# A change to a kernel

A Trainium2 kernel in Tile. Each change is traced through the code before it is run; then its result is given, and at the end why.

## The inputs

From the reference program:

~~~python
D_MODEL = 1024
BATCH = 1
SEQ = 2048
DEPTH = 1
PLE_DIM = 256
EXPAND = 2
D_MIX = EXPAND * D_MODEL
GLA_WIDTH = D_MIX // 2
GLA_HEADS = 4
GLA_KEY_WIDTH = GLA_WIDTH // 2
GLA_HEAD_K = GLA_KEY_WIDTH // GLA_HEADS
GLA_HEAD_V = GLA_WIDTH // GLA_HEADS
GLA_GATE_RANK = 16
GLA_GATE_NORMALIZER = 16.0
GLA_CHUNK = 64
SSD_WIDTH = D_MIX - GLA_WIDTH
SSD_HEAD_DIM = 64
SSD_HEADS = SSD_WIDTH // SSD_HEAD_DIM
SSD_GROUPS = 2
SSD_HEADS_PER_GROUP = SSD_HEADS // SSD_GROUPS
SSD_STATE = 128
SSD_CONV = 4
SSD_CHUNK = 64
SSD_CONV_DIM = SSD_WIDTH + 2 * SSD_GROUPS * SSD_STATE
EPS = 1e-6
SPLIT_SIZES = (GLA_KEY_WIDTH, GLA_KEY_WIDTH, GLA_WIDTH, GLA_WIDTH, GLA_GATE_RANK, SSD_WIDTH, SSD_CONV_DIM, SSD_HEADS)
D_IN_PROJ = sum(SPLIT_SIZES)
kernel_name = 'hymba_gla_ssd_hybrid_block'
_first_inputs = setup_inputs
_narrow_inputs = setup_inputs
~~~

The reference program's inputs, by name, type and shape:

~~~text
x: float32 [1, 2048, 1024]
p: float32 [1, 1, 2048, 256]
norm_w: float32 [1, 1024]
w_in: float32 [1, 1024, 5664]
gla_gate_up: float32 [1, 16, 512]
gla_gate_b: float32 [1, 512]
gla_norm_w: float32 [1, 256]
conv_w: float32 [1, 4, 1536]
conv_b: float32 [1, 1536]
dt_bias: float32 [1, 16]
a_log: float32 [1, 16]
d_skip: float32 [1, 16]
ssd_norm_w: float32 [1, 1024]
w_out: float32 [1, 2048, 1024]
w_pe: float32 [1, 256, 1024]
w_pe_gate: float32 [1, 1024, 1024]
pe_norm_w: float32 [1, 1024]
final_norm_w: float32 [1024]
~~~

## The kernel

This version passes the check below. Parts that the changes do not touch are left out, as marked.

~~~python
from contextlib import ExitStack
import concourse.bass as bass
from concourse import mybir
from concourse._compat import with_exitstack
F32 = mybir.dt.float32
F32R = mybir.dt.float32r
BF16 = mybir.dt.bfloat16
I32 = mybir.dt.int32
AF = mybir.ActivationFunctionType
ALU = mybir.AluOpType
PSUM = bass.MemoryType.PSUM
DRAM = bass.MemoryType.DRAM
P = 128
D = 1024
KT = D // P
TB = 512
NT = TB // P
EPS = 1e-6
GH = 4
SCALE_K = P ** -0.5
C_NW, C_PW, C_FW, C_SW, C_GW, C_D, C_CW, C_CB, C_DTB, C_AL = 0, 8, 16, 24, 32, 34, 42, 90, 102, 118
C_N = 134
M_ID, M_TRI, M_ONE, M_N = 0, 128, 256, 384
SB = {"tmp": 4, "wraw": 2, "whi": 4, "wlo": 4, "rb": 1, "urb": 1, "v": 1, "amh": 1, "bc": 2, "sg": 1, "qm": 2, "km": 2, "kn": 1, "st": 2,
      "bt": 1, "ctl": 1, "xs": 1, "cb": 1, "bn": 1, "xd": 2, "xh": 1, "ec": 1, "em": 3, "sq": 1, "lrT": 1}
T_B, T_C, T_XS, T_Z, T_Q, T_K = 0, 2, 4, 12, 20, 24
@with_exitstack
def hybrid_kernel(ctx, tc, x_nat, x_t, p_t, w_t, w_n0, w_n, w_o, w_g, w_p, prm, gup, cst, out):
    nc = tc.nc
    mm = nc.tensor.matmul
    act = nc.scalar.activation
    tt = nc.vector.tensor_tensor
    stt = nc.vector.scalar_tensor_tensor
    NB = x_t.shape[0]
    const = ctx.enter_context(tc.tile_pool(name="const", bufs=1))
    state = ctx.enter_context(tc.tile_pool(name="state", bufs=1))
    big = ctx.enter_context(tc.tile_pool(name="big", bufs=1))
    wp = ctx.enter_context(tc.tile_pool(name="wp", bufs=2))
    sb = ctx.enter_context(tc.tile_pool(name="sb", bufs=2))
    sm = ctx.enter_context(tc.tile_pool(name="sm", bufs=2))
    psd = ctx.enter_context(tc.tile_pool(name="psd", bufs=4, space=PSUM))
    pss = ctx.enter_context(tc.tile_pool(name="pss", bufs=4, space=PSUM))
    dr = ctx.enter_context(tc.tile_pool(name="dr", bufs=2, space=DRAM))
    cf = const.tile([P, M_N], F32, name="cf")
    pr = const.tile([P, C_N], F32, name="pr")
    nc.sync.dma_start(out=pr, in_=prm)
    ht0 = big.tile([P, KT, TB], F32, name="ht", tag="ht")
    raw0 = wp.tile([P, 1152], F32, name="wraw", tag="wraw", bufs=SB["wraw"])
    nc.sync.dma_start(out=ht0[:, 0, :], in_=x_t[0, :, 0, :])
    nc.sync.dma_start(out=raw0[:, 0:576], in_=w_n0[0, :, 0:576])
    nc.sync.dma_start(out=ht0[:, 1, :], in_=x_t[0, :, 1, :])
    nc.sync.dma_start(out=ht0[:, 2, :], in_=x_t[0, :, 2, :])
    nc.sync.dma_start(out=raw0[:, 576:1152], in_=w_n0[0, :, 576:1152])
    nc.sync.dma_start(out=ht0[:, 3, :], in_=x_t[0, :, 3, :])
    ident = cf[:, M_ID:M_ID + P]
    tri = cf[:, M_TRI:M_TRI + P]
    ones = cf[:, M_ONE:M_ONE + P]
    rst = const.tile([P, TB], BF16, name="rst")
    maski = const.tile([P, P], I32, name="maski")
    eps1 = const.tile([P, 1], F32, name="eps1")
    nc.vector.memset(eps1, EPS)
    eps4 = const.tile([P, 1], F32, name="eps4")
    nc.vector.memset(eps4, 4.0 * EPS)
    aneg = const.tile([P, 16], F32, name="aneg")
    act(out=aneg[:, 0:1], in_=eps1, func=AF.Exp)
    hcw = const.tile([P, 60], F32, name="hcw")
    hgw = const.tile([P, 2], F32, name="hgw")
    gst = const.tile([P, 512], F32R, name="gst")
    def late_consts():
        nc.gpsimd.memset(rst, 1.0)
        nc.gpsimd.memset(rst.rearrange("p (a b) -> p a b", b=P)[:, :, 0:1], 0.0)
        nc.vector.tensor_copy(out=maski, in_=tri)
        nc.vector.tensor_scalar_mul(out=hcw, in0=pr[:, C_CW:C_CW + 60], scalar1=0.5)
        nc.vector.tensor_scalar_mul(out=hgw, in0=pr[:, C_GW:C_GW + 2], scalar1=0.5)
        graw = sb.tile([P, 512], F32, name="graw", tag="tmp", bufs=SB["tmp"])
        nc.sync.dma_start(out=graw, in_=gup)
        nc.scalar.copy(out=gst, in_=graw)
        for r in (32, 96):
            tt(out=gst[r:r + 32], in0=graw[r:r + 32], in1=gst[r:r + 32].bitcast(F32), op=ALU.subtract)
    def first_loads():
        for k in range(4, KT):
            nc.sync.dma_start(out=ht0[:, k, :], in_=x_t[0, :, k, :])
    halo = state.tile([P, 12, 3], F32, name="halo")
    gT = []
    for h in range(GH):
        t = state.tile([P, 256], F32, name=f"gT{h}")
        nc.gpsimd.memset(t, 0.0)
        gT.append(t)
    sS = []
    for g in range(2):
        t = state.tile([P, 512], F32, name=f"sS{g}")
        nc.gpsimd.memset(t, 0.0)
        sS.append(t)
    gD = []
    for h in range(GH):
        t = sm.tile([P, NT + 1], F32, name="gD", tag=f"gD{h}", bufs=2)
        nc.gpsimd.memset(t, 0.0)
        gD.append(t)
    LAST_TAGS = {KT - 4: ("qm", "km", "qm", "km"), KT - 3: ("em", "em", "em", "amh")}
    plan = []
    for b in range(NB):
        def natural(src):
            plan.extend((src[i], 1152 if src is w_n0 else 1024, None) for i in range(2))
        def tseq(lst, tags=None):
            plan.extend((s, 1024, tags) for s in lst)
        def oseq(q):
            plan.extend((w_o[q, i], 1024, None) for i in range(4))
        natural(w_n0)
        if b == 0:
            natural(w_n[0])
        tseq([w_t[T_B], w_t[T_C]] + [w_t[T_XS + i] for i in range(2)])
        if b:
            natural(w_n[0])
        tseq([w_t[T_XS + i] for i in range(2, 4)])
        tseq([w_t[T_Q], w_t[T_K], w_t[T_Q + 1], w_t[T_K + 1]])
        tseq([w_t[T_Z + i] for i in range(4)])
        natural(w_n[1])
        natural(w_n[2])
        tseq([w_t[T_B + 1], w_t[T_C + 1]])
        oseq(2)
        tseq([w_t[T_XS + 4 + i] for i in range(2)])
        natural(w_n[3])
        tseq([w_t[T_XS + 4 + i] for i in range(2, 4)])
        natural(w_n[4])
        tseq([w_t[T_Q + 2], w_t[T_K + 2]])
        oseq(0)
        natural(w_n[5])
        natural(w_n[6])
        tseq([w_t[T_Q + 3], w_t[T_K + 3]])
        tseq([w_t[T_Z + 4 + i] for i in range(4)])
        oseq(1)
        oseq(3)
        for i in range(8):
            if i % 4 == 0:
                tseq([w_p[i // 4]])
            tseq([w_g[i]], LAST_TAGS.get(i) if b == NB - 1 else None)
    ready = []
    cursor = [0]
    def prep_w(raw=None):
        if cursor[0] == len(plan):
            return
        src, n, tags = plan[cursor[0]]
        cursor[0] += 1
        if raw is None:
            raw = wp.tile([P, n], F32, name="wraw", tag="wraw", bufs=SB["wraw"])
            nc.sync.dma_start(out=raw, in_=src)
        res = []
        hn = n // 2
        for i in range(2):
            pool, th, tl = (sb, tags[2 * i], tags[2 * i + 1]) if tags else (wp, "whi", "wlo")
            hi = pool.tile([P, hn], F32R, name="whi", tag=th, bufs=SB[th])
            lo = pool.tile([P, hn], F32R, name="wlo", tag=tl, bufs=SB[tl])
            s = raw[:, i * hn:(i + 1) * hn]
            nc.scalar.copy(out=hi, in_=s)
            tt(out=lo, in0=s, in1=hi.bitcast(F32), op=ALU.subtract)
            res.append((hi, lo))
        ready.append(res)
    def take_w():
        while len(ready) < 2 and cursor[0] < len(plan):
            prep_w()
        return ready.pop(0)
    side = []
    def step():
        for g in list(side):
            try:
                next(g)
            except StopIteration:
                side.remove(g)
    def drain(g):
        while g in side:
            step()
    def dense_t(rhi, rlo, n=TB, wt=None):
        ps = psd.tile([P, TB], F32, name="psd")[:, 0:n]
        wt = wt or take_w()
        for i in range(2):
            hi, lo = wt[i]
            for kk in range(4):
                k = 4 * i + kk
                sl = slice(kk * P, (kk + 1) * P)
                mm(out=ps, lhsT=hi[:, sl], rhs=rhi(k), start=(k == 0), stop=False)
                mm(out=ps, lhsT=hi[:, sl], rhs=rlo(k), start=False, stop=False)
                mm(out=ps, lhsT=lo[:, sl], rhs=rhi(k), start=False, stop=(k == KT - 1))
        return ps
    def dense_n(n, ug):
        per = 2 if n == 256 else 1
        banks = [psd.tile([P, TB], F32, name="psd") for _ in range(NT // per)]
        outs = [banks[t // per][:, (t % per) * n:(t % per + 1) * n] for t in range(NT)]
        for i in range(2):
            wt = take_w()
            for t in range(NT):
                for kk in range(4):
                    k = 4 * i + kk
                    hi, lo = wt[kk // 2]
                    sl = slice((kk % 2) * n, (kk % 2 + 1) * n)
                    ts = slice(t * P, (t + 1) * P)
                    first = k == 0 and t % per == 0
                    last = k == KT - 1
                    mm(out=outs[t], lhsT=ug(0, k)[:, ts], rhs=hi[:, sl], start=first, stop=False,
                       skip_group_check=True)
                    mm(out=outs[t], lhsT=ug(0, k)[:, ts], rhs=lo[:, sl], start=False, stop=False,
                       skip_group_check=True)
                    mm(out=outs[t], lhsT=ug(1, k)[:, ts], rhs=hi[:, sl], start=False, stop=last,
                       skip_group_check=True)
            if i == 0:
                step()
        return banks, outs
    def rsqrt_tiny(s, n, scale, eps):
        ms = sm.tile([P, n], F32, name="ms", tag="ms")
        nc.vector.tensor_scalar(out=ms, in0=s, scalar1=scale, scalar2=eps, op0=ALU.mult, op1=ALU.add)
        y = sm.tile([P, n], F32, name="yy", tag="yy")
        sh = sm.tile([P, n], I32, name="sh", tag="sh")
        nc.vector.tensor_scalar(out=sh, in0=ms.bitcast(I32), scalar1=1, scalar2=None,
                                op0=ALU.logical_shift_right)
        nc.vector.tensor_scalar(out=y.bitcast(I32), in0=sh, scalar1=-1, scalar2=0x5F3759DF,
                                op0=ALU.mult, op1=ALU.add)
        q = sm.tile([P, n], F32, name="qq", tag="qq")
        c = 0.375 ** 0.5
        tt(out=q, in0=y, in1=y, op=ALU.mult)
# ... lines 219 to 221 left out
        tt(out=q, in0=y, in1=y, op=ALU.mult)
        stt(out=q, in0=q, scalar=-0.5, in1=ms, op0=ALU.mult, op1=ALU.mult)
        stt(out=y, in0=q, scalar=1.5, in1=y, op0=ALU.add, op1=ALU.mult)
        return y
    def rstd_ln(ps, scale, eps_ap, n=TB, tag="rb"):
        ms = sb.tile([P, n], F32, name="rms", tag="tmp", bufs=SB["tmp"])
        act(out=ms, in_=ps, func=AF.Identity, scale=scale, bias=eps_ap)
        y = sb.tile([P, n], F32, name="rbc", tag=tag, bufs=SB[tag])
        act(out=y, in_=ms, func=AF.Ln)
        act(out=y, in_=y, func=AF.Exp, scale=-0.5)
        q = sb.tile([P, n], F32, name="rq", tag="tmp", bufs=SB["tmp"])
        act(out=q, in_=y, func=AF.Square)
        stt(out=q, in0=q, scalar=-0.5, in1=ms, op0=ALU.mult, op1=ALU.mult)
        stt(out=y, in0=q, scalar=1.5, in1=y, op0=ALU.add, op1=ALU.mult)
        return y
    def sum_bc(*parts, n=TB):
        ps = pss.tile([P, TB], F32, name="pss")[:, 0:n]
        for i, a in enumerate(parts):
            mm(out=ps, lhsT=ones, rhs=a, start=(i == 0), stop=(i == len(parts) - 1))
        return ps
    def rstd_tok(parts, scale, eps, n=TB):
        nt = n // P
        ps = pss.tile([P, TB], F32, name="pss")
        for i, a in enumerate(parts):
            for t in range(nt):
                mm(out=ps[:, t:t + 1], lhsT=a[:, t * P:(t + 1) * P], rhs=ones[:, 0:1],
                   start=(i == 0 and t == 0), stop=(i == len(parts) - 1), skip_group_check=True)
        return rsqrt_tiny(ps[:, 0:nt], nt, scale, eps)
    def bcast_tok(rs, nt=NT):
        dg = sb.tile([P, nt, P], F32, name="dg", tag="tmp", bufs=SB["tmp"])
        for t in range(nt):
            nc.vector.tensor_scalar_mul(out=dg[:, t, :], in0=ident, scalar1=rs[:, t:t + 1])
        return sum_bc(dg.rearrange("p a b -> p (a b)"), n=nt * P)
    class SumSq:
        def __init__(self, eng=None, tag="sq"):
            self.acc = None
            self.tag = tag
            self.eng = eng or nc.gpsimd
        def add(self, src, cs=slice(0, TB), last=False):
            if self.acc is None:
                self.acc = sb.tile([P, TB], F32, name="sq0", tag=self.tag, bufs=SB[self.tag])
                act(out=self.acc, in_=src, func=AF.Square)
                return
            sq = sb.tile([P, cs.stop - cs.start], F32, name="sqt", tag="tmp", bufs=SB["tmp"])
            act(out=sq, in_=src, func=AF.Square)
            if last:
                return (self.acc[:, cs], sq)
            self.eng.tensor_tensor(out=self.acc[:, cs], in0=self.acc[:, cs], in1=sq, op=ALU.add)
    def u_scale_steps(b, res):
        hs = sm.tile([P, 2, NT], F32, name="uss", tag="uss")
        for t in range(NT):
            r = slice(b * TB + t * P, b * TB + (t + 1) * P)
            xn = [sb.tile([P, D // 2], F32, name="xn", tag="bc", bufs=SB["bc"]) for _ in range(2)]
            for i in range(2):
                nc.sync.dma_start(out=xn[i], in_=x_nat[r, i * (D // 2):(i + 1) * (D // 2)])
            yield
            for i in range(2):
                act(out=xn[i], in_=xn[i], func=AF.Square, accum_out=hs[:, i, t:t + 1])
        ss = sm.tile([P, NT], F32, name="us", tag="us")
        tt(out=ss, in0=hs[:, 0], in1=hs[:, 1], op=ALU.add)
# ... lines 282 to 284 left out
        rb = sb.tile([P, TB], F32, name="urb", tag="urb", bufs=SB["urb"])
        nc.scalar.copy(out=rb, in_=ps)
        res.append(rb)
    def u_steps(b, rb, res, src=None):
        u = big.tile([P, 2, KT, TB], F32R, name="u", tag="u")
        res.append(u)
        for k in range(KT):
            xp = sb.tile([P, TB], F32, name="xp", tag="tmp", bufs=SB["tmp"])
            if src is None:
                nc.sync.dma_start(out=xp, in_=x_t[b, :, k, :])
            stt(out=xp, in0=xp if src is None else src[:, k, :], scalar=pr[:, C_NW + k:C_NW + k + 1], in1=rb, op0=ALU.mult, op1=ALU.mult)
            nc.scalar.copy(out=u[:, 0, k, :], in_=xp)
            eng = nc.gpsimd if src is None or k % 2 else nc.vector
            eng.tensor_tensor(out=u[:, 1, k, :], in0=xp, in1=u[:, 0, k, :].bitcast(F32), op=ALU.subtract)
            yield
    corr = []
    def halo_corr():
        w = hcw[:, 0:48].rearrange("p (c j) -> p c j", j=4)
        c = sm.tile([P, 12, 3], F32, name="corr", tag="corr", bufs=1)
        q = sm.tile([P, 12, 2], F32, name="corq", tag="corq", bufs=1)
        mul = nc.gpsimd.tensor_tensor
        mul(out=c, in0=halo, in1=w[:, :, 0:1].broadcast_to([P, 12, 3]), op=ALU.mult)
        for j in (1, 2):
            n = 3 - j
            mul(out=q[:, :, 0:n], in0=halo[:, :, j:3], in1=w[:, :, j:j + 1].broadcast_to([P, 12, n]), op=ALU.mult)
            mul(out=c[:, :, 0:n], in0=c[:, :, 0:n], in1=q[:, :, 0:n], op=ALU.add)
        corr[:] = [c]
    def conv_silu(ps, cc, dst):
        acc = sb.tile([P, TB], F32, name="acc", tag="tmp", bufs=SB["tmp"])
# ... lines 314 to 322 left out
        th = sb.tile([P, TB], F32, name="th", tag="tmp", bufs=SB["tmp"])
        act(out=th, in_=acc, func=AF.Tanh)
        stt(out=dst, in0=th, scalar=1.0, in1=acc, op0=ALU.add, op1=ALU.mult)
    def lr_steps(lrn, lrT, dtr, cx):
        lps = pss.tile([P, TB], F32, name="pss")
        for t in range(NT):
            nc.tensor.transpose(out=lps[:, t * P:(t + 1) * P], in_=lrn[:, t].rearrange("p a b -> p (a b)"),
                                identity=ident)
        nc.scalar.copy(out=lrT, in_=lps)
        tt(out=lrT[64:128], in0=lps[64:128], in1=lrT[64:128].bitcast(F32), op=ALU.subtract)
        NS = NT * 16
        flat = lambda a: a.rearrange("p a b -> p (a b)")
        dtf = flat(dtr)
        wk = sb.tile([P, 5, NS], F32, name="wk", tag="tmp", bufs=SB["tmp"])
# ... lines 337 to 341 left out
        tt(out=s1, in0=e, in1=r, op=ALU.mult)
        tt(out=s2, in0=s1, in1=s1, op=ALU.mult)
# ... lines 344 to 347 left out
        dt = sm.tile([P, NT, 16], F32, name="dt", tag="dt", bufs=1)
        stt(out=flat(dt), in0=dtf, scalar=0.0, in1=po, op0=ALU.max, op1=ALU.add)
        dta = sm.tile([P, NT, 16], F32, name="dta", tag="dta", bufs=1)
        tt(out=dta, in0=dt, in1=aneg.unsqueeze(1).broadcast_to([P, NT, 16]), op=ALU.mult)
# ... lines 352 to 356 left out
        cps = pss.tile([P, TB], F32, name="pss")
        mm(out=cps[:, 0:NS], lhsT=tri, rhs=flat(dta), start=True, stop=True)
        mm(out=cps[:, NS:2 * NS], lhsT=ones, rhs=flat(dta), start=True, stop=True)
        tps = pss.tile([P, TB], F32, name="pss")
        for t in range(NT):
            mm(out=tps[0:16, t * P:(t + 1) * P], lhsT=dta[:, t, :], rhs=tri, start=True, stop=True)
        ct = sb.tile([P, TB], F32, name="ct", tag="tmp", bufs=SB["tmp"])
        nc.vector.tensor_copy(out=ct[0:16], in_=tps[0:16])
        ect = sb.tile([P, TB], F32, name="ect", tag="tmp", bufs=SB["tmp"])
        act(out=ect[0:16], in_=tps[0:16], func=AF.Exp)
        cd = dr.tile([NT, 16, P], F32, name="cd")
        nc.gpsimd.dma_start(out=cd.rearrange("t h i -> h t i"), in_=ct[0:16].rearrange("h (t i) -> h t i", i=P))
        ecd = dr.tile([NT, 16, P], F32, name="ecd")
        nc.gpsimd.dma_start(out=ecd.rearrange("t h i -> h t i"), in_=ect[0:16].rearrange("h (t i) -> h t i", i=P))
        cum = sm.tile([P, NT, 16], F32, name="cum", tag="cum", bufs=1)
        nc.vector.tensor_copy(out=flat(cum), in_=cps[:, 0:NS])
        elast = sm.tile([P, NT, 16], F32, name="elast", tag="elast", bufs=1)
        act(out=flat(elast), in_=cps[:, NS:2 * NS], func=AF.Exp)
        dte = sm.tile([P, NT, 16], F32, name="dte", tag="dte", bufs=1)
        tt(out=flat(dte), in0=cps[:, NS:2 * NS], in1=flat(cum), op=ALU.subtract)
        act(out=flat(dte), in_=flat(dte), func=AF.Exp)
        cx.update(dt=dt, cum=cum, elast=elast, dte=dte, cd=cd, ecd=ecd)
    def loga_steps(lrT, heads, bcs):
        for h in heads:
            gps = pss.tile([P, TB], F32, name="pss")
            mm(out=gps, lhsT=gst[:, h * P:(h + 1) * P], rhs=lrT, start=True, stop=True)
            e = sb.tile([P, TB], F32, name="ge", tag="tmp", bufs=SB["tmp"])
            act(out=e, in_=gps, func=AF.Abs)
            act(out=e, in_=e, func=AF.Exp, scale=-1.0)
            act(out=e, in_=e, func=AF.Ln, bias=1.0)
            stt(out=e, in0=gps, scalar=0.0, in1=e, op0=ALU.min, op1=ALU.subtract)
            bc = sb.tile([P, NT, P], F32, name="bc", tag="bc", bufs=SB["bc"])
            nc.vector.tensor_tensor_scan(out=bc.rearrange("p a b -> p (a b)"), data0=rst, data1=e,
                                         initial=0.0, op0=ALU.mult, op1=ALU.add)
            bcs[h] = bc
        yield
    def gla_decay(h, bc):
        b63 = sm.tile([P, NT], F32, name="b63", tag="b63")
        nc.vector.tensor_copy(out=b63, in_=bc[:, :, 63])
        gd = sm.tile([P, NT + 1], F32, name="gD", tag=f"gD{h}", bufs=2)
        nc.vector.tensor_copy(out=gd[:, 0:1], in_=gD[h][:, NT:NT + 1])
        tt(out=gd[:, 1:NT + 1], in0=bc[:, :, P - 1], in1=b63, op=ALU.subtract)
        gD[h] = gd
        fs = sm.tile([P, NT], F32, name="fs", tag="fs")
        tt(out=fs, in0=gd[:, 0:NT], in1=b63, op=ALU.add)
        act(out=fs, in_=fs, func=AF.Exp, scale=1.0 / 16)
        tt(out=bc, in0=bc, in1=b63.unsqueeze(2).broadcast_to([P, NT, P]), op=ALU.subtract)
        qm = sb.tile([P, NT, P], F32, name="qm", tag="qm", bufs=SB["qm"])
        km = sb.tile([P, NT, P], F32, name="km", tag="km", bufs=SB["km"])
        act(out=qm, in_=bc, func=AF.Exp, scale=1.0 / 16)
        act(out=km, in_=bc, func=AF.Exp, scale=-1.0 / 16)
        return fs, qm, km
    def split3(ps, a, v, t, stop):
        mm(out=ps, lhsT=a[:, 0, t, :], rhs=v[:, 0, t, :], start=True, stop=False)
        mm(out=ps, lhsT=a[:, 0, t, :], rhs=v[:, 1, t, :], start=False, stop=False)
        mm(out=ps, lhsT=a[:, 1, t, :], rhs=v[:, 0, t, :], start=False, stop=stop)
    def gla_steps(h, v, sg, fs, qm, km, mq):
        sps = pss.tile([P, TB], F32, name="pss")
        tps = pss.tile([P, TB], F32, name="pss")
        for t in range(NT):
            mm(out=sps[:, t * P:(t + 1) * P], lhsT=km[:, t, :], rhs=qm[:, t, :], start=True, stop=True)
        am = sb.tile([P, NT, P], F32, name="am", tag="tmp", bufs=SB["tmp"])
        nc.gpsimd.memset(am, 0.0)
        nc.vector.copy_predicated(out=am, mask=maski.unsqueeze(1).broadcast_to([P, NT, P]),
                                  data=sps.rearrange("p (a b) -> p a b", b=P))
        amh = sb.tile([P, 2, NT, P], F32R, name="amh", tag="amh", bufs=SB["amh"])
        nc.scalar.copy(out=amh[:, 0], in_=am)
        tt(out=amh[:, 1], in0=am, in1=amh[:, 0].bitcast(F32), op=ALU.subtract)
        for t in range(NT):
            nc.tensor.transpose(out=tps[:, t * P:(t + 1) * P], in_=km[:, t, :], identity=ident)
        kn = sb.tile([P, 2, NT, P], F32R, name="kn", tag="kn", bufs=SB["kn"])
        tp3 = tps.rearrange("p (a b) -> p a b", b=P)
        nc.scalar.copy(out=kn[:, 0], in_=tp3)
        tt(out=kn[:, 1], in0=tp3, in1=kn[:, 0].bitcast(F32), op=ALU.subtract)
        yield
        ss = sm.tile([P, NT], F32, name="gss", tag="gss")
        rs_in = []
        for i in range(2):
            ops = pss.tile([P, TB], F32, name="pss")
            ups = pss.tile([P, TB], F32, name="pss")
            rs_in.append(ops)
            for j in range(2):
# ... lines 439 to 441 left out
                st = sb.tile([P, 256], F32, name="st", tag="st", bufs=SB["st"])
# ... lines 443 to 454 left out
        for e2 in range(2):
            ps = pss.tile([P, TB], F32, name="pss")
# ... lines 457 to 466 left out
    def ssd_steps(g, bt, ctl, xs, cx):
        h8 = slice(8 * g, 8 * g + 8)
        S = sS[g]
        S3 = S.rearrange("p (h c) -> p h c", c=64)
        dt, cum, elast, dte, cd, ecd = (cx[n] for n in ("dt", "cum", "elast", "dte", "cd", "ecd"))
        bps = pss.tile([P, TB], F32, name="pss")
        for t in range(NT):
            nc.tensor.transpose(out=bps[:, t * P:(t + 1) * P], in_=bt[:, t, :], identity=ident)
        bn = sb.tile([P, 2, NT, P], F32R, name="bn", tag="bn", bufs=SB["bn"])
        bp3 = bps.rearrange("p (a b) -> p a b", b=P)
        nc.scalar.copy(out=bn[:, 0], in_=bp3)
        tt(out=bn[:, 1], in0=bp3, in1=bn[:, 0].bitcast(F32), op=ALU.subtract)
        cps = pss.tile([P, TB], F32, name="pss")
        for t in range(NT):
            mm(out=cps[:, t * P:(t + 1) * P], lhsT=bt[:, t, :], rhs=ctl[:, t, :], start=True, stop=True)
        cb = sb.tile([P, NT, P], F32, name="cb", tag="cb", bufs=SB["cb"])
        tt(out=cb, in0=cps.rearrange("p (a b) -> p a b", b=P),
           in1=tri.unsqueeze(1).broadcast_to([P, NT, P]), op=ALU.mult)
        def make_x(t):
            xps = pss.tile([P, TB], F32, name="pss")
            for m in range(4):
                nc.tensor.transpose(out=xps[:, m * P:(m + 1) * P], in_=xs[:, m, t * P:(t + 1) * P], identity=ident)
            xd = sb.tile([P, 8, 64], F32, name="xd", tag="xd", bufs=SB["xd"])
            tt(out=xd, in0=xps.rearrange("p (h c) -> p h c", c=64),
               in1=dt[:, t, h8].unsqueeze(2).broadcast_to([P, 8, 64]), op=ALU.mult)
            xe = sb.tile([P, 8, 64], F32, name="xe", tag="tmp", bufs=SB["tmp"])
            nc.gpsimd.tensor_tensor(out=xe, in0=xd, in1=dte[:, t, h8].unsqueeze(2).broadcast_to([P, 8, 64]),
                                    op=ALU.mult)
            xh = sb.tile([P, 2, 512], F32R, name="xh", tag="xh", bufs=SB["xh"])
# ... lines 496 to 499 left out
        def make_m(t):
            ems = []
            for q in range(2):
                em = sb.tile([P, 4, P], F32, name="em", tag="em", bufs=SB["em"])
# ... lines 504 to 512 left out
            ec = sb.tile([P, 4, P], F32, name="ec", tag="ec", bufs=SB["ec"])
# ... lines 514 to 521 left out
        for t in range(NT):
# ... lines 523 to 525 left out
            ips = pss.tile([P, TB], F32, name="pss")
# ... lines 527 to 529 left out
            yps = pss.tile([P, TB], F32, name="pss")
# ... lines 531 to 534 left out
            nps = pss.tile([P, TB], F32, name="pss")
# ... lines 536 to 550 left out
    def ssd_norm_steps(g, xs, sqs, mq):
        yield
        ps = sum_bc(sqs.acc)
        y = rstd_ln(ps, 1.0 / 512, eps4)
        for m in range(4):
            stt(out=xs[:, m, :], in0=xs[:, m, :], scalar=pr[:, C_SW + 4 * g + m:C_SW + 4 * g + m + 1],
                in1=y, op0=ALU.mult, op1=ALU.mult)
            nc.scalar.copy(out=mq[:, 0, m, :], in_=xs[:, m, :])
            nc.gpsimd.tensor_tensor(out=mq[:, 1, m, :], in0=xs[:, m, :], in1=mq[:, 0, m, :].bitcast(F32), op=ALU.subtract)
    def final_steps(b, ht, parts, cs, deng, pool=()):
        n = cs.stop - cs.start
        if b == NB - 1:
# ... lines 563 to 565 left out
            if pool:
                yf = sb.tile([P, n], F32, name="yf", tag="urb", bufs=SB["urb"])
# ... lines 568 to 571 left out
        for d in range(KT):
# ... lines 573 to 577 left out
            else:
                stt(out=hd, in0=hd, scalar=w, in1=yf if yp is None else yp, op0=ALU.mult, op1=ALU.mult)
            if d % 2:
                deng.dma_start(out=out[b, :, d - 1:d + 1, cs], in_=ht[:, d - 1:d + 1, cs])
                yield
    def new_mq():
        return big.tile([P, 2, 4, TB], F32R, name="mq", tag="mq", bufs=2)
# ... lines 585 to 587 left out
    um = [new_mq(), new_mq()]
    usq = [SumSq(), SumSq(nc.vector, "urb")]
    def first_split(k):
        w = pr[:, C_NW + k:C_NW + k + 1]
        hi, lo = um[k // 4][:, 0, k % 4, :], um[k // 4][:, 1, k % 4, :]
        act(out=hi, in_=ht0[:, k, :], func=AF.Copy, scale=w)
        stt(out=lo, in0=ht0[:, k, :], scalar=w, in1=hi.bitcast(F32), op0=ALU.mult, op1=ALU.subtract)
    first_split(0)
    prep_w(raw0)
# ... lines 597 to 600 left out
    for k in range(4, KT):
        first_split(k)
        usq[k % 2].add(ht0[:, k, :])
        if k == 5:
            prep_w()
            nc.sync.dma_start(out=cf, in_=cst)
    tt(out=usq[0].acc, in0=usq[0].acc, in1=usq[1].acc, op=ALU.add)
    with tc.high_priority():
        rn = rstd_tok((usq[0].acc,), 1.0 / D, EPS)
    def first_u_steps():
        with tc.high_priority():
            rb = bcast_tok(rn)
        act(out=aneg, in_=pr[:, C_AL:C_AL + 16], func=AF.Exp)
        nc.vector.tensor_scalar_mul(out=aneg, in0=aneg, scalar1=-1.0)
        yield from u_steps(0, rb, ures, ht0)
    pending_final = None
    for b in range(NB):
        if b:
            u = ures.pop(0)
        else:
            gu = first_u_steps()
            side.append(gu)
            step()
        ug = lambda s, k: u[:, s, k, :]
        urhi = lambda k: u[:, 0, k, :]
        urlo = lambda k: u[:, 1, k, :]
        if pending_final is not None:
            side.append(pending_final)
        cx = {}
        bcs = {}
        umg = lambda s, k: um[k // 4][:, s, k % 4, :]
        vx = []
        def dense_v(h):
            n = 256 if h else 288
            if b == 0 and h == 0:
                banks, outs = dense_n(n, umg)
            else:
                banks, outs = dense_n(n, ug)
            v = sb.tile([P, 2, NT, 256], F32R, name="v", tag="v", bufs=SB["v"])
            if h == 0:
                for t in range(NT):
                    if b:
                        nc.scalar.copy(out=v[:, 0, t, :], in_=outs[t][:, 0:256])
                    else:
                        if t % 2 == 0:
                            vx.append(sb.tile([P, 2, 256], F32, name="vx", tag="em", bufs=SB["em"]))
                        act(out=vx[-1][:, t % 2, :], in_=outs[t][:, 0:256], func=AF.Copy, scale=rn[:, t:t + 1])
            else:
                for i in range(2):
                    ps = banks[i].rearrange("p (a b) -> p a b", b=256)
                    hi = v[:, 0, 2 * i:2 * i + 2, :]
                    nc.scalar.copy(out=hi, in_=ps)
                    tt(out=v[:, 1, 2 * i:2 * i + 2, :], in0=ps, in1=hi.bitcast(F32), op=ALU.subtract)
            return v, outs
        def g_unit(un=None, after=None):
            banks, outs = dense_n(256, un or ug)
            if after is not None:
                after()
            sg = sb.tile([P, NT, 256], F32, name="sg", tag="sg", bufs=SB["sg"])
            for i in range(2):
                sl = sg[:, 2 * i:2 * i + 2, :].rearrange("p a b -> p (a b)")
                src = banks[i]
                if un is not None:
                    src = sb.tile([P, TB], F32, name="gx", tag="tmp", bufs=SB["tmp"])
                    for j in range(2):
                        act(out=src[:, j * 256:(j + 1) * 256], in_=outs[2 * i + j], func=AF.Copy,
                            scale=rn[:, 2 * i + j:2 * i + j + 1])
                act(out=sl, in_=src, func=AF.Tanh, scale=0.5)
                stt(out=sl, in0=sl, scalar=1.0, in1=src, op0=ALU.add, op1=ALU.mult)
            return sg
        def qk_units(h):
            fs, qm, km = gla_decay(h, bcs[h])
            qf = qm.rearrange("p a b -> p (a b)")
            kf = km.rearrange("p a b -> p (a b)")
            ps = dense_t(urhi, urlo)
            stt(out=qf, in0=ps, scalar=SCALE_K, in1=qf, op0=ALU.mult, op1=ALU.mult)
            step()
            ps = dense_t(urhi, urlo)
            tt(out=kf, in0=ps, in1=kf, op=ALU.mult)
            step()
            return fs, qm, km
        def gla_units(h, v, mq, sg=None, fqk=None):
            if sg is None:
                sg = g_unit()
                step()
            gen = gla_steps(h, v, sg, *(fqk or qk_units(h)), mq)
            side.append(gen)
            return gen
        def ssd_units(g, before, between):
            ps = dense_t(urhi, urlo)
            bt = sb.tile([P, NT, P], F32, name="bt", tag="bt", bufs=SB["bt"])
# ... lines 692 to 694 left out
            ctl = sb.tile([P, NT, P], F32, name="ctl", tag="ctl", bufs=SB["ctl"])
# ... lines 696 to 698 left out
            xs = sb.tile([P, 4, TB], F32, name="xs", tag="xs", bufs=SB["xs"])
# ... lines 700 to 705 left out
            gen = ssd_steps(g, bt, ctl, xs, cx)
            side.append(gen)
            return xs, gen, mid
        def z_units(g, xs, mq):
            sqs = SumSq()
            for m in range(4):
                ps = dense_t(urhi, urlo)
                th = sb.tile([P, TB], F32, name="zth", tag="tmp", bufs=SB["tmp"])
                act(out=th, in_=ps, func=AF.Tanh, scale=0.5)
                stt(out=th, in0=th, scalar=1.0, in1=ps, op0=ALU.add, op1=ALU.mult)
                tt(out=xs[:, m, :], in0=xs[:, m, :], in1=th, op=ALU.mult)
                sqs.add(xs[:, m, :])
                step()
            gen = ssd_norm_steps(g, xs, sqs, mq)
            side.append(gen)
            return gen
        def out_proj(ht, mq, done=None):
            for d2 in range(4):
                wt = take_w()
                for i in range(2):
                    d = 2 * d2 + i
                    ps = psd.tile([P, TB], F32, name="psd")
                    hi, lo = wt[i]
                    for k in range(4):
                        sl = slice(k * P, (k + 1) * P)
                        mm(out=ps, lhsT=hi[:, sl], rhs=mq[:, 0, k, :], start=(k == 0), stop=False)
                        mm(out=ps, lhsT=hi[:, sl], rhs=mq[:, 1, k, :], start=False, stop=False)
                        mm(out=ps, lhsT=lo[:, sl], rhs=mq[:, 0, k, :], start=False, stop=(k == 3))
                    tt(out=ht[:, d, :], in0=ht[:, d, :], in1=ps, op=ALU.add)
                    if done is not None:
                        done(d)
                step()
        lrn = sb.tile([P, NT, 4, 32], F32, name="lrn", tag="xd", bufs=SB["xd"])
# ... lines 739 to 741 left out
        dtr = sm.tile([P, NT, 16], F32, name="dtr", tag="dtr", bufs=1)
        for t in range(NT):
            r = 1.0 if b else rn[:, t:t + 1]
            nc.vector.tensor_scalar_mul(out=lrn[:, t, :, 0:16],
                                        in0=outs[t][:, 256:272].unsqueeze(1).broadcast_to([P, 4, 16]), scalar1=r)
            stt(out=dtr[:, t, :], in0=outs[t][:, 272:288], scalar=r, in1=pr[:, C_DTB:C_DTB + 16],
                op0=ALU.mult, op1=ALU.add)
            if b:
                tt(out=v0[:, 1, t, :], in0=outs[t][:, 0:256], in1=v0[:, 0, t, :].bitcast(F32), op=ALU.subtract)
        step()
        if b == 0:
            late_consts()
            def first_evac():
                drain(gu)
                for i in range(2):
                    vs = v0[:, :, 2 * i:2 * i + 2, :]
                    nc.scalar.copy(out=vs[:, 0], in_=vx[i])
                    nc.gpsimd.tensor_tensor(out=vs[:, 1], in0=vx[i], in1=vs[:, 0].bitcast(F32), op=ALU.subtract)
            sg0 = g_unit(umg, first_evac)
            u = ures.pop(0)
        lrT = sb.tile([P, TB], F32R, name="lrT", tag="lrT", bufs=SB["lrT"])
        ps = dense_t(urhi, urlo)
        bt0 = sb.tile([P, NT, P], F32, name="bt", tag="bt", bufs=SB["bt"])
        conv_silu(ps, 8, bt0.rearrange("p a b -> p (a b)"))
        side.append(lr_steps(lrn, lrT, dtr, cx))
        step()
        ps = dense_t(urhi, urlo)
        ctl0 = sb.tile([P, NT, P], F32, name="ctl", tag="ctl", bufs=SB["ctl"])
        conv_silu(ps, 10, ctl0.rearrange("p a b -> p (a b)"))
        step()
        xs = sb.tile([P, 4, TB], F32, name="xs", tag="xs", bufs=SB["xs"])
        for m in range(4):
            ps = dense_t(urhi, urlo)
            conv_silu(ps, m, xs[:, m, :])
            if m == 1:
                side.append(loga_steps(lrT, (0, 1), bcs))
            step()
            if m == 1 and b:
                sg0 = g_unit()
                step()
        gs = ssd_steps(0, bt0, ctl0, xs, cx)
        side.append(gs)
        if b:
            ht = big.tile([P, KT, TB], F32, name="ht", tag="ht")
            nc.sync.dma_start(out=ht, in_=x_t[b])
        else:
            ht = ht0
        mqa = new_mq()
# ... lines 790 to 794 left out
        v1, _ = dense_v(1)
        step()
        g1 = gla_units(1, v1, mqa, None, fqk)
        def mid_v2():
            drain(g1)
            r = dense_v(2)[0]
            step()
            return r
        def mid_c():
            drain(gn)
            out_proj(ht, mqc)
            side.append(loga_steps(lrT, (2, 3), bcs))
        xs, gs, v2 = ssd_units(1, mid_c, mid_v2)
        mqb = new_mq()
# ... lines 809 to 811 left out
        v3, _ = dense_v(3)
        step()
        g3 = gla_units(3, v3, mqb)
        drain(gs)
        if b + 1 < NB:
            gr = u_scale_steps(b + 1, rbs)
            side.append(gr)
        mqd = new_mq()
        gn = z_units(1, xs, mqd)
        drain(g3)
        if b + 1 < NB:
            drain(gr)
        out_proj(ht, mqb)
        drain(gn)
        if b + 1 < NB:
            gu = u_steps(b + 1, rbs.pop(), ures)
            side.append(gu)
        hw = [None, None]
        hsq = SumSq()
        def h_done(d):
            if d % 4 == 0:
                hw[d // 4] = new_mq()
            hd = ht[:, d, :]
            w = pr[:, C_PW + d:C_PW + d + 1]
            hq = hw[d // 4]
            act(out=hq[:, 0, d % 4, :], in_=hd, func=AF.Copy, scale=w)
            stt(out=hq[:, 1, d % 4, :], in0=hd, scalar=w, in1=hq[:, 0, d % 4, :].bitcast(F32),
                op0=ALU.mult, op1=ALU.subtract)
            hsq.add(hd)
        out_proj(ht, mqd, h_done)
        praw = wp.tile([P, 2 * TB], F32, name="praw", tag="wraw", bufs=SB["wraw"])
        nc.sync.dma_start(out=praw, in_=p_t[b])
        pbl = sb.tile([P, 2, 2 * TB], F32R, name="pbl", tag="v", bufs=SB["v"])
        pb, pl = pbl[:, 0], pbl[:, 1]
        nc.scalar.copy(out=pb, in_=praw)
        tt(out=pl, in0=praw, in1=pb.bitcast(F32), op=ALU.subtract)
        yh = None
        last = b == NB - 1
        full, h0, h1 = slice(0, TB), slice(0, TB // 2), slice(TB // 2, TB)
        if last:
            jobs = [(d, full) for d in range(KT - 4)] + [(d, hf) for hf in (h0, h1) for d in range(KT - 4, KT)]
        else:
            jobs = [(d, full) for d in range(KT)]
        fsq = SumSq()
        gw = {}
        tails = []
        for d, cs in jobs:
            n = cs.stop - cs.start
            if d % 4 == 0 and cs.start == 0:
                wpe = take_w()
                pp = sb.tile([P, 4, TB], F32, name="pp", tag="xs", bufs=SB["xs"])
                for j in range(4):
                    pps = psd.tile([P, TB], F32, name="psd")
                    for k in range(2):
                        sl = slice(j * P, (j + 1) * P)
                        hi, lo = wpe[k]
                        ks = slice(k * TB, (k + 1) * TB)
                        mm(out=pps, lhsT=hi[:, sl], rhs=pb[:, ks], start=(k == 0), stop=False)
                        mm(out=pps, lhsT=hi[:, sl], rhs=pl[:, ks], start=False, stop=False)
                        mm(out=pps, lhsT=lo[:, sl], rhs=pb[:, ks], start=False, stop=(k == 1))
                    nc.scalar.copy(out=pp[:, j, :], in_=pps)
                if yh is None:
                    yh = rstd_ln(sum_bc(hsq.acc), 1.0 / D, eps1)
                step()
# ... lines 876 to 878 left out
            th = sb.tile([P, n], F32, name="gth", tag="tmp", bufs=SB["tmp"])
            tt(out=th, in0=yh[:, cs], in1=gps, op=ALU.mult)
            act(out=th, in_=th, func=AF.Tanh, scale=0.5)
            stt(out=th, in0=th, scalar=1.0, in1=pp[:, d % 4, cs], op0=ALU.add, op1=ALU.mult)
            stt(out=ht[:, d, cs], in0=th, scalar=0.5, in1=ht[:, d, cs], op0=ALU.mult, op1=ALU.add)
            parts = fsq.add(ht[:, d, cs], cs, last=(d == KT - 1 and last))
            step()
            if d == KT - 1:
                fin = final_steps(b, ht, parts or (fsq.acc,), cs, nc.sync if last else nc.gpsimd,
                                  (() if not last else range(4, 8) if cs.start == 0 else ()))
                if last:
                    tails.append(fin)
            if last and (d, cs) in jobs[-4:-1]:
                next(tails[0])
        while side:
            step()
        for f in tails:
# ... lines 896 to 898 left out
def pack(x, p, norm_w, w_in, gla_gate_up, gla_gate_b, gla_norm_w, conv_w, conv_b, dt_bias, a_log, d_skip,
# ... lines 900 to 905 left out
    T = x.shape[0]
    nb = T // TB
    f = np.float32
    def tchunk(m):
        r, n = m.shape
        return m.reshape(r // P, P, n // P, P).transpose(2, 1, 0, 3)
    def nchunk(m):
        n = m.shape[1]
        return m.reshape(2, 4, P, n).transpose(0, 2, 1, 3).reshape(2, P, 4 * n)
    o = {}
    q0, k0, v0, g0, l0, z0, x0, b0, c0, d0 = 0, 512, 1024, 2048, 3072, 3088, 4112, 5136, 5392, 5648
# ... lines 917 to 919 left out
    o["p_t"] = c(p.T.reshape(2, P, nb, TB).transpose(2, 1, 0, 3).reshape(nb, P, 2 * TB))
    o["w_t"] = c(np.concatenate([tchunk(w[:, a:a + n]) for a, n in tcols], 0).reshape(28, P, KT * P))
    o["w_n0"] = c(nchunk(np.concatenate([w[:, v0:v0 + 256], w[:, l0:l0 + 16], w[:, d0:d0 + 16]], 1)))
    nat = []
    for h in range(GH):
        if h:
            nat.append(nchunk(w[:, v0 + 256 * h:v0 + 256 * h + 256]))
        nat.append(nchunk(w[:, g0 + 256 * h:g0 + 256 * h + 256]))
    o["w_n"] = c(np.stack(nat))
    wo = np.asarray(w_out)[0].reshape(4, 4, P, 4, 2, P)
    o["w_o"] = c(wo.transpose(0, 3, 2, 4, 1, 5).reshape(4, 4, P, 1024))
    o["w_g"] = c(tchunk(np.asarray(w_pe_gate)[0]).reshape(8, P, KT * P))
    o["w_p"] = c(np.asarray(w_pe)[0].reshape(2, P, 2, 512).transpose(2, 1, 0, 3).reshape(2, P, 1024))
    def cols(a, n):
        return np.asarray(a).reshape(n, P).T
    rows = lambda a: np.broadcast_to(np.asarray(a).reshape(1, 16), (P, 16))
    cw = np.asarray(conv_w)[0].reshape(4, 12, P).transpose(2, 1, 0).reshape(P, 48)
# ... lines 937 to 946 left out
    o["cst"] = c(np.concatenate([np.eye(P, dtype=f), np.triu(np.ones((P, P), f)), np.ones((P, P), f)], 1))
    return o
_ORDER = ["x_nat", "x_t", "p_t", "w_t", "w_n0", "w_n", "w_o", "w_g", "w_p", "prm", "gup", "cst"]
def kernel(**inputs):
# ... lines 951 to 957 left out
    for name in _ORDER:
        a = packed[name]
        arrays[name] = a
        args.append(nc.dram_tensor(name, a.shape, mybir.dt.from_np(a.dtype), kind="ExternalInput").ap())
    nb = packed["x_t"].shape[0]
    args.append(nc.dram_tensor("out_t", (nb, P, KT, TB), F32, kind="ExternalOutput").ap())
# ... lines 964 to 966 left out
    y = np.asarray(r.results[0]["out_t"])
    return np.ascontiguousarray(y.transpose(0, 3, 2, 1).reshape(1, nb * TB, D))
~~~

## The check

Each version is built for the chip and then run in the instruction-level simulator with its race detector on. The run must end, and the outputs must be finite and agree with the reference within bounds. A version can fail by a data race, a semaphore race, a deadlock, NaN or inf, wrong values, a read of memory that it has not written, or a refusal by the build. The simulator fills memory that was never written with NaN and refuses most reads of bytes that still belong to an earlier tile. Tile gives a tile its slot at its first write; tiles of one tag take their slots in the order in which the code first writes them, while other ready work may be reordered; a deadlock over slots is found when the kernel is built.

## Change 1, to the kernel above

~~~diff
--- before.py
+++ after.py
@@ -21,7 +21,7 @@
 C_NW, C_PW, C_FW, C_SW, C_GW, C_D, C_CW, C_CB, C_DTB, C_AL = 0, 8, 16, 24, 32, 34, 42, 90, 102, 118
 C_N = 134
 M_ID, M_TRI, M_ONE, M_N = 0, 128, 256, 384
-SB = {"tmp": 4, "wraw": 2, "whi": 4, "wlo": 4, "rb": 1, "urb": 1, "v": 1, "amh": 1, "bc": 2, "sg": 1, "qm": 2, "km": 2, "kn": 1, "st": 2,
+SB = {"tmp": 4, "wraw": 2, "whl": 4, "rb": 1, "urb": 1, "v": 1, "amh": 1, "bc": 2, "sg": 1, "qm": 2, "km": 2, "kn": 1, "st": 2,
       "bt": 1, "ctl": 1, "xs": 1, "cb": 1, "bn": 1, "xd": 2, "xh": 1, "ec": 1, "em": 3, "sq": 1, "lrT": 1}
 T_B, T_C, T_XS, T_Z, T_Q, T_K = 0, 2, 4, 12, 20, 24
 @with_exitstack
@@ -100,63 +100,96 @@
     plan = []
     for b in range(NB):
         def natural(src):
-            plan.extend((src[i], 1152 if src is w_n0 else 1024, None) for i in range(2))
-        def tseq(lst, tags=None):
-            plan.extend((s, 1024, tags) for s in lst)
+            if src == 0:
+                plan.extend((w_n0[i], ("n0", i), 1152, b, None) for i in range(2))
+            else:
+                plan.extend((w_n[src - 1, i], ("n", src, i), 1024, b, None) for i in range(2))
+        def tseq(*lst):
+            plan.extend((w_t[j], ("t", j), 1024, b, None) for j in lst)
         def oseq(q):
-            plan.extend((w_o[q, i], 1024, None) for i in range(4))
-        natural(w_n0)
+            plan.extend((w_o[q, i], ("o", q, i), 1024, b, None) for i in range(4))
+        natural(0)
         if b == 0:
-            natural(w_n[0])
-        tseq([w_t[T_B], w_t[T_C]] + [w_t[T_XS + i] for i in range(2)])
+            natural(1)
+        tseq(T_B, T_C, T_XS, T_XS + 1)
         if b:
-            natural(w_n[0])
-        tseq([w_t[T_XS + i] for i in range(2, 4)])
-        tseq([w_t[T_Q], w_t[T_K], w_t[T_Q + 1], w_t[T_K + 1]])
-        tseq([w_t[T_Z + i] for i in range(4)])
-        natural(w_n[1])
-        natural(w_n[2])
-        tseq([w_t[T_B + 1], w_t[T_C + 1]])
+            natural(1)
+        tseq(T_XS + 2, T_XS + 3)
+        tseq(T_Q, T_K, T_Q + 1, T_K + 1)
+        tseq(*(T_Z + i for i in range(4)))
+        natural(2)
+        natural(3)
+        tseq(T_B + 1, T_C + 1)
         oseq(2)
-        tseq([w_t[T_XS + 4 + i] for i in range(2)])
-        natural(w_n[3])
-        tseq([w_t[T_XS + 4 + i] for i in range(2, 4)])
-        natural(w_n[4])
-        tseq([w_t[T_Q + 2], w_t[T_K + 2]])
+        tseq(T_XS + 4, T_XS + 5)
+        natural(4)
+        tseq(T_XS + 6, T_XS + 7)
+        natural(5)
+        tseq(T_Q + 2, T_K + 2)
         oseq(0)
-        natural(w_n[5])
-        natural(w_n[6])
-        tseq([w_t[T_Q + 3], w_t[T_K + 3]])
-        tseq([w_t[T_Z + 4 + i] for i in range(4)])
+        natural(6)
+        natural(7)
+        tseq(T_Q + 3, T_K + 3)
+        tseq(*(T_Z + 4 + i for i in range(4)))
         oseq(1)
         oseq(3)
         for i in range(8):
             if i % 4 == 0:
-                tseq([w_p[i // 4]])
-            tseq([w_g[i]], LAST_TAGS.get(i) if b == NB - 1 else None)
+                plan.append((w_p[i // 4], ("p", i // 4), 1024, b, None))
+            plan.append((w_g[i], ("g", i), 1024, b, LAST_TAGS.get(i) if b == NB - 1 else None))
     ready = []
     cursor = [0]
+    kept = {}
+    unsaved = []
+    def save_w():
+        while unsaved:
+            dst, t = unsaved.pop(0)
+            nc.sync.dma_start(out=dst, in_=t.bitcast(F32))
+    def split_w(src, key, n, raw):
+        if raw is None:
+            raw = wp.tile([P, n], F32, name="wraw", tag="wraw", bufs=SB["wraw"])
+            nc.sync.dma_start(out=raw, in_=src)
+        save_w()
+        hn = n // 2
+        kept[key] = dr.tile([2, P, 2, hn], F32, name="wk_" + "_".join(map(str, key)),
+                            tag="wk_" + "_".join(map(str, key)), bufs=1)
+        res = []
+        for i in range(2):
+            t = wp.tile([P, 2, hn], F32R, name="whl", tag="whl", bufs=SB["whl"])
+            s = raw[:, i * hn:(i + 1) * hn]
+            nc.scalar.copy(out=t[:, 0, :], in_=s)
+            tt(out=t[:, 1, :], in0=s, in1=t[:, 0, :].bitcast(F32), op=ALU.subtract)
+            unsaved.append((kept[key][i], t))
+            res.append((t[:, 0, :], t[:, 1, :]))
+        return res
+    def load_w(key, n, tags, at):
+        save_w()
+        hn = n // 2
+        res = []
+        for i in range(2):
+            if tags:
+                pair = []
+                for j in range(2):
+                    tg = tags[2 * i + j]
+                    t = sb.tile([P, hn], F32R, name="wsp", tag=tg, bufs=SB[tg])
+                    nc.sync.dma_start(out=t.bitcast(F32), in_=kept[key][i, :, j, :])
+                    pair.append(t)
+                res.append(tuple(pair))
+                continue
+            tg = "wraw" if at % 3 == 2 else "whl"
+            t = wp.tile([P, 2, hn], F32R, name="wkl", tag=tg, bufs=SB[tg])
+            nc.sync.dma_start(out=t.bitcast(F32), in_=kept[key][i])
+            res.append((t[:, 0, :], t[:, 1, :]))
+        return res
     def prep_w(raw=None):
         if cursor[0] == len(plan):
             return
-        src, n, tags = plan[cursor[0]]
+        src, key, n, pb_, tags = plan[cursor[0]]
+        at = cursor[0]
         cursor[0] += 1
-        if raw is None:
-            raw = wp.tile([P, n], F32, name="wraw", tag="wraw", bufs=SB["wraw"])
-            nc.sync.dma_start(out=raw, in_=src)
-        res = []
-        hn = n // 2
-        for i in range(2):
-            pool, th, tl = (sb, tags[2 * i], tags[2 * i + 1]) if tags else (wp, "whi", "wlo")
-            hi = pool.tile([P, hn], F32R, name="whi", tag=th, bufs=SB[th])
-            lo = pool.tile([P, hn], F32R, name="wlo", tag=tl, bufs=SB[tl])
-            s = raw[:, i * hn:(i + 1) * hn]
-            nc.scalar.copy(out=hi, in_=s)
-            tt(out=lo, in0=s, in1=hi.bitcast(F32), op=ALU.subtract)
-            res.append((hi, lo))
-        ready.append(res)
+        ready.append(split_w(src, key, n, raw) if pb_ == 0 else load_w(key, n, tags, at))
     def take_w():
-        while len(ready) < 2 and cursor[0] < len(plan):
+        while cursor[0] < len(plan) and len(ready) < (2 if plan[cursor[0]][3] == 0 else 3):
             prep_w()
         return ready.pop(0)
     side = []
~~~

### Trace

1. The diff, hunk by hunk.
 - `SB`: "whi": 4 and "wlo": 4 become "whl": 4.
 - `plan`: entries become `(src, key, n, block, tags)`. The weight order is meant to stay the same.
 - `kept`, `unsaved`, `save_w`: split weights are stored to DRAM tiles, one tag per key with `bufs=1`.
 - `split_w`: used in block 0, with one `whl` tile per half holding both hi and lo.
 - `load_w`: used in later blocks. It loads the pair from DRAM into `whl`, into `wraw` when `at % 3 == 2`, or into the `LAST_TAGS` tags.
 - `prep_w` chooses between the two; `take_w` now fills `ready` to 2 (block 0) or 3 (later blocks).

2. Space. Before: wraw 2×4608, whi 4×2304, wlo 4×2304, which is 27648 bytes per partition. After: wraw 2×4608 and whl 4×(2·576·4 = 4608), which is 9216 + 18432 = 27648. A `wkl` tile in `wraw` is at most 2·576·4 = 4608, so the slot size holds. The total is unchanged.

3. Plan order. By old entry sizes, `natural(1)` is `w_n[0]`, `natural(2)` is `w_n[1]`, up to `natural(7)` for `w_n[6]`. `T_XS + 4, T_XS + 5` and `T_XS + 6, T_XS + 7` match the old ranges. Keys are distinct within a block, and each recurs once in every block, so `kept[key]` is written in block 0 before any block 1 load of it.

4. Is every split saved before its load? `split_w` appends two pairs to `unsaved`; the next `split_w` or `load_w` calls `save_w()`. The last pair of block 0 (entry 69) is flushed by the `load_w` for entry 70. Each save reads a tile whose slot is not reused until entry k+2, and that reuse waits for the tile's accessors, the DMA among them. Tile orders the DRAM write and read through the tile. Shapes agree: `kept[key][i]` is [P, 2, hn], as is `t`; `kept[key][i, :, j, :]` is [P, hn], as is `wsp`. The DMAs run between F32 views, so there is no cast on the sync queue.

5. Block 0 slots. `take_w` holds two ready entries and returns one. A new entry takes two of four `whl` slots, replacing the entry whose matmuls have already been written in the code. First trips: entry 0 in slots 0-1, entry 1 in 2-3, entry 2 in 0-1 after entry 0's use. Raw tiles in `wraw` are freed by the copy and the subtract. No cycle appears.

6. Later blocks, general case. Three entries are held: the one in use and two ready. Any three consecutive indices contain one with `at % 3 == 2` (two `wraw` slots) and two others (four `whl` slots). Entry k+3 reuses entry k's slots, and entry k's matmuls precede it in the code. At the block 0 boundary, the take of 69 prepares 70 (`whl`) and 71 (71 % 3 = 2, `wraw`), while 69 holds the other `whl` pair; this fits. The weight stream alone is sound.

7. Who else uses `wraw`? One printed line does: `praw = wp.tile([P, 2 * TB], F32, name="praw", tag="wraw", bufs=SB["wraw"])`, in every block, after `out_proj(ht, mqd, h_done)`. Formerly the only other holders were raw tiles, freed as soon as they were split. Now they can be finished weights waiting for matmuls. Does a ready entry own both slots when `praw` needs one?

8. Entry count per block: n0 2, n1 2, t 4, t 2, qk 4, z 4, n2-n3 4, t 2, o2 4, t 2, n4 2, t 2, n5 2, qk 2, o0 4, n6-n7 4, qk 2, z 4, o1 4, o3 4, which sums to 60. Then p0 is 60, g0 61, ..., p1 65, g7 69; total 70. The shifted `natural(1)` in block 0 does not alter the totals. SEQ 2048 over TB 512 gives NB = 4.

9. The state when `praw` is written. The last `take_w` in `out_proj(ht, mqd, h_done)` returns entry 59 (o3, 3) after filling `ready` to 59, 60, 61. So p0 and g0 have their loads written in the code before `praw`'s DMA.
 - Block 1: p0 is at 130 (130 % 3 = 1, `whl`); g0 is at 131 (131 % 3 = 2, `wraw`). Both `wraw` slots belong to g0's two halves.
 - Block 2: p0 is at 200 (200 % 3 = 2, `wraw`). Both slots belong to p0.
 - Block 3: p0 at 270 and g0 at 271 give remainders 0 and 1; the `wraw` holder is 269, which is o3's last entry, already consumed.

10. Block 2 followed through. `nc.sync.dma_start(out=praw, in_=p_t[b])` is the first write of `praw`, third in tag order behind p0's two tiles, so it needs one of them released. Release needs their readers finished: `mm(out=pps, lhsT=hi[:, sl], rhs=pb[:, ks], ...)` with `hi, lo = wpe[k]`, for k = 0 and 1. Those read `pb`, written by `nc.scalar.copy(out=pb, in_=praw)`, which needs `praw`. The cycle is praw → slot → p0 matmuls → pb → praw. Since tag order is fixed, `praw` cannot go ahead of p0's loads. No reordering breaks this.

11. Block 1, met earlier. `praw` waits for g0's matmuls. Could those run first? The line producing `gps` is among the omitted ones (876 to 878). If it is `dense_t`, its `psd` tile comes after the four `pps` tiles of tag `psd`, whose first write needs `pb`; then block 1 closes the same cycle. Block 2 does not depend on that line.

12. Remaining places. In block 3, g4 and g5 go to `LAST_TAGS`, g6 (278 % 3 = 2) to `wraw` and g7 (279) to `whl`; p1 (275, `wraw`) is used before, so the held pairs fit. Whether omitted lines use `SB["whi"]` cannot be seen.

13. Weighing. Data flow, shapes and space hold. The borrowed `wraw` slots collide with `praw`: likely in block 1, certain in block 2 on every schedule. A slot cycle is found while building, before any simulation, so the forecast is a deadlock.

Verdict before the run: it deadlocks (chance of passing: 4 in 100).

### Result

The version deadlocked.

~~~text
DeadlockException: Deadlock detected!
Tile ht_9361 (needed by I-9362, InstDMACopy from kernel.py::819) is waiting for a slot of tag 'ht' (without tag= or offset=, a tile's tag is its name) of pool 'big' (bufs=1); all of that tag's slots are held by ht_5319.
Tile praw_8387 (needed by I-8388, InstDMACopy from kernel.py::876) is waiting for a slot of tag 'wraw' of pool 'wp' (bufs=2); all of that tag's slots are held by wkl_8340, wkl_8342.
Tile wkl_8445 (needed by I-8446, InstDMACopy from kernel.py::181) is waiting for a slot of tag 'whl' of pool 'wp' (bufs=4); all of that tag's slots are held by wkl_8292, wkl_8294, wkl_8392, wkl_8394.
If the tiles on a line above must be live at the same time, raise bufs= for their tag or give some of them another tag.
  line 997, in kernel: with tile.TileContext(nc) as tc:
~~~

## Trying a fix

Steps 9 to 11 found it. praw_8387 is refused by `wraw`, held by wkl_8340 and wkl_8342: likely block 1's g0, entry 131. The `whl` and `ht` waits are likely downstream. `praw` needs slots that no waiting weight can hold; short-lived `tmp` halves supply them, for block 2 too.

~~~diff
--- before.py
+++ after.py
@@ -873,10 +873,12 @@
             hsq.add(hd)
         out_proj(ht, mqd, h_done)
-        praw = wp.tile([P, 2 * TB], F32, name="praw", tag="wraw", bufs=SB["wraw"])
-        nc.sync.dma_start(out=praw, in_=p_t[b])
         pbl = sb.tile([P, 2, 2 * TB], F32R, name="pbl", tag="v", bufs=SB["v"])
         pb, pl = pbl[:, 0], pbl[:, 1]
-        nc.scalar.copy(out=pb, in_=praw)
-        tt(out=pl, in0=praw, in1=pb.bitcast(F32), op=ALU.subtract)
+        for k in range(2):
+            ks = slice(k * TB, (k + 1) * TB)
+            praw = sb.tile([P, TB], F32, name="praw", tag="tmp", bufs=SB["tmp"])
+            nc.sync.dma_start(out=praw, in_=p_t[b, :, ks])
+            nc.scalar.copy(out=pb[:, ks], in_=praw)
+            tt(out=pl[:, ks], in0=praw, in1=pb[:, ks].bitcast(F32), op=ALU.subtract)
         yh = None
         last = b == NB - 1
~~~

Each `praw` half takes 2048 bytes, as the printed `tmp` tiles of `TB` columns do, so space does not grow. Its copy and subtract follow at once and need only the `v` slot, whose readers precede them through `drain(g3)`. `wraw` then serves the weight stream alone, which steps 5, 6 and 12 find sound. The risk is a later fault that the deadlock hid, in the DRAM round trip or an omitted line. Chance of passing: 87 in 100.

The patched version passed the check.

The patched version passes, so the slot cycle at `praw` is gone and no later fault shows; it was not run on a chip. The patch cures the fault for the check and keeps the stored weights and the borrowed `wraw` slots. It gives up the single load of `p_t[b]`: two half loads now share the `tmp` rotation. The printed plan gives entry 131 as block 1's g0, but that g0's matmuls must wait for `praw` rests on the left-out `gps` lines.

## Why change 1 failed

The rule that decides the case is stated with the check: a tile gets its slot at its first write, the tiles of one tag are first written in code order, and a deadlock over slots is found when the kernel is built. In the passing kernel `praw` also used `wraw`, but only raw tiles shared that tag, and each was freed by its own split, without waiting for the matmuls of its own entry.

On a chip. The build stops while the instructions are being ordered, so no program exists and nothing reaches a chip.

The trace in hindsight. Steps 7 to 9 decided it: `praw` shares `wraw` with weights that wait for matmuls. Block 1, which step 11 left open because of the omitted `gps` lines, is the one the ids fit. Step 10's block 2 cycle recounts correctly (200 % 3 = 2, p0 holds both slots), but the message does not show it.

Step 6 is false at the boundary: "the take of 69 prepares 70 (`whl`) and 71". The take of 68 prepares 69 and then, since the limit becomes 3 at cursor 70, also 70; the take of 69 prepares only 71. Entry 70's `whl` tiles then wait for 68's matmuls, which closes no cycle. Step 9's filling to 59, 60, 61 holds only from block 1 on, counted within the block; in block 0 the limit is 2, so only p0 is prepared before `praw`, which does not change the verdict.

Step 12's doubt about `SB["whi"]` is settled: the build got past tracing the kernel, and the patched version passes.

To carry over. When tiles that wait for later instructions are moved into a shared tag, follow all users of that tag in the order of their first writes. A tile that finds every slot held needs at least one holder that can be released without it; if every release depends on that tile, directly or through other tiles, the build deadlocks. Where the choice of tag depends on an index, check each case.
